# A change to a kernel

A Trainium2 kernel in raw Bass. Each change is traced through the code before it is run; then its result is given, and at the end why.

## The inputs

From the reference program:

~~~python
D_MODEL = 1024
BATCH = 1
SEQ = 1024
DEPTH = 1
DEC_BATCH = 8
DEC_SEQ = 1
PAST_LEN = 512
PAGE_SIZE = 128
HEAD_DIM = 64
DIL_GROUPS = ((128, 1), (512, 4), (2048, 16))
HEADS_PER_GROUP = 4
N_ATTN_HEADS = HEADS_PER_GROUP * len(DIL_GROUPS)
ATTN_W = N_ATTN_HEADS * HEAD_DIM
ATTN_OUT_W = HEADS_PER_GROUP * HEAD_DIM
STRIDE_STEPS = 128
CHUNK = 128
SG_GROUPS = 4
SG_GROUP_W = 128
SG_W = SG_GROUPS * SG_GROUP_W
D_FF = -(-8 * D_MODEL // (3 * 256)) * 256
IN_W = 3 * ATTN_W + 2 * SG_W + 2 * D_MODEL
EPS = 1e-6
SCALE = HEAD_DIM ** -0.5
NEG = -1e30
kernel_name = 'gated_dilated_attn_gmlp_decoder_step'
_drawn_inputs = setup_inputs
def setup_inputs(seed: int = 0) -> dict:
    key = jax.random.key(seed)
    ks = jax.random.split(key, 24)
    f32 = jnp.float32
    def nrm(k, shape, scale):
        return jax.random.normal(k, shape, f32) * scale
    def gain(k, shape):
        return 1.0 + 0.05 * jax.random.normal(k, shape, f32)
    cache_len = [min(w, PAST_LEN) for (w, _) in DIL_GROUPS]
    return {
        'x_prompt': nrm(ks[0], (BATCH, SEQ, D_MODEL), 1.0),
        'x_sample': nrm(ks[1], (DEC_BATCH, DEC_SEQ, D_MODEL), 1.0),
        'cache_win0': nrm(ks[2], (DEPTH, DEC_BATCH, cache_len[0], 2, HEADS_PER_GROUP, HEAD_DIM), 1.0),
        'cache_win1': nrm(ks[3], (DEPTH, DEC_BATCH, cache_len[1], 2, HEADS_PER_GROUP, HEAD_DIM), 1.0),
        'cache_win2': nrm(ks[4], (DEPTH, DEC_BATCH, cache_len[2], 2, HEADS_PER_GROUP, HEAD_DIM), 1.0),
        'g_mix_pre': gain(ks[5], (DEPTH, D_MODEL)),
        'g_mix_post': gain(ks[6], (DEPTH, D_MODEL)),
        'g_ffn_pre': gain(ks[7], (DEPTH, D_MODEL)),
        'g_ffn_post': gain(ks[8], (DEPTH, D_MODEL)),
        'w_in': nrm(ks[9], (DEPTH, D_MODEL, IN_W), D_MODEL ** -0.5),
        'ln_v_g': gain(ks[10], (DEPTH, SG_W)),
        'ln_v_b': nrm(ks[11], (DEPTH, SG_W), 0.02),
        'w_sg': nrm(ks[12], (DEPTH, SG_GROUPS, CHUNK, CHUNK), 0.5 * CHUNK ** -0.5),
        'b_sg': 1.0 + nrm(ks[13], (DEPTH, SG_GROUPS, CHUNK), 0.1),
        'w_proj_attn': nrm(ks[14], (DEPTH, ATTN_OUT_W, D_MODEL), ATTN_OUT_W ** -0.5),
        'w_proj_sg': nrm(ks[15], (DEPTH, SG_W, D_MODEL), SG_W ** -0.5),
        'w_out': nrm(ks[16], (DEPTH, D_MODEL, D_MODEL), D_MODEL ** -0.5),
        'w_gate': nrm(ks[17], (DEPTH, D_MODEL, D_FF), D_MODEL ** -0.5),
        'w_up': nrm(ks[18], (DEPTH, D_MODEL, D_FF), D_MODEL ** -0.5),
        'w_down': nrm(ks[19], (DEPTH, D_FF, D_MODEL), D_FF ** -0.5),
    }
def setup_inputs(seed=0):
    import zlib
    import numpy as np
    out = dict(_drawn_inputs(seed))
    spreads = {}
    factors = {'ln_v_b': 2.759}
    for name, (base, spread) in spreads.items():
        noise = np.random.default_rng([zlib.crc32(name.encode()), seed]).standard_normal(out[name].shape)
        drawn = base * np.exp(spread * noise) if base else spread * noise
        out[name] = __import__('jax').numpy.asarray(drawn.astype(out[name].dtype))
    for name, factor in factors.items():
        out[name] = (out[name] * factor).astype(out[name].dtype)
    return out
~~~

## The kernel

This version passes the check below. Parts that the changes do not touch are left out, as marked.

~~~python
from contextlib import ExitStack
import concourse.bass as bass
from concourse import mybir
ALU = mybir.AluOpType
ACT = mybir.ActivationFunctionType
F32 = mybir.dt.float32
F32R = mybir.dt.float32r
BF16 = mybir.dt.bfloat16
I32 = mybir.dt.int32
P = 128
D = 1024
KD = D // P
SEQ = 1024
NS = 8
NT = SEQ + NS
TG = NT // 3
HD = 64
SLOTS = 4
GROUPS = 3
AW = 768
# ... lines 21 to 27 left out
CKEYS = (128, 128, 32)
# ... lines 29 to 40 left out
FG = 4
# ... lines 42 to 50 left out
        self.eng, self.sem, self.n, self.term = eng, sem, 0, 0
# ... lines 52 to 63 left out
def build(nc, A, O):
    ctx = ExitStack()
    sem = lambda name: ctx.enter_context(nc.semaphore(name))
    base = (nc.sbuf_base + 31) // 32 * 32
    RB = KD * NT * 4
    R = [base + RB * i for i in range(5)]
    W = base + 5 * RB
    R4 = base + 4 * RB
    X = R4 + RB
    W = nc.sbuf_usable_end // 32 * 32 - 6 * 4096
    XEND = W
    def at(name, shape, dt, off):
        n = 4 if dt in (F32, F32R, I32) else 2
        for s in shape[1:]:
            n *= s
        assert off + n <= nc.sbuf_usable_end, (name, off, n)
        return nc.alloc_sbuf_tensor_at(name, shape, dt, offset=off), off + (n + 31) // 32 * 32
    with ctx:
# ... lines 82 to 84 left out
        h_hi, _ = at("h_hi", [P, KD, NT], F32R, R[0])
        h_lo, _ = at("h_lo", [P, KD, NT], F32R, R[1])
        xT, _ = at("xT", [P, KD, NT], F32, R[0])
        oa_hi, _o = at("oa_hi", [P, 2, NT], F32R, R[1])
        oa_lo, _o = at("oa_lo", [P, 2, NT], F32R, _o)
        pt, _o = at("pt", [P, 4, TG], F32, _o)
        f_hi, _ = at("f_hi", [P, KD, NT], F32R, R[1])
        mb, _ = at("mb", [P, KD, NT], F32, R[2])
        m_hi, _ = at("m_hi", [P, KD, NT], F32R, R[2])
        f_lo, _ = at("f_lo", [P, KD, NT], F32R, R[2])
        uv, _ = at("uv", [P, 8, NT], F32, R[3])
        ob_hi, _o = at("ob_hi", [P, 4, NT], F32R, R[3])
        ob_lo, _ = at("ob_lo", [P, 4, NT], F32R, _o)
        m_lo, _ = at("m_lo", [P, KD, NT], F32R, R[3])
        y2, _ = at("y2", [P, KD, NT], F32, R[3])
        g_pre, _o = at("g_pre", [P, D], F32, R[2])
        lnvg, _o = at("lnvg", [P, SGW], F32, _o)
        lnvb, _o = at("lnvb", [P, SGW], F32, _o)
        bsg, _o = at("bsg", [P, 4, P], F32, _o)
        wsg, _o = at("wsg", [P, 4, P], F32, _o)
        wsT, _o = at("wsT", [P, 4, P], F32, _o)
        vc, _o = at("vc", [P, 4, P], F32, _o)
        vt, _o = at("vt", [P, SGW], F32, _o)
        mixt, _o = at("mixt", [P, 4, P], F32, _o)
        w00, _o = at("w00", [NS, 8], F32, _o)
        vw, _o = at("vw", [NS, SGW], F32, _o)
        iot, _o = at("iot", [P, 256], I32, _o)
        iom, _o = at("iom", [P, 256], I32, _o)
        gpack, _o = at("gpack", [24, P], F32, _o)
        assert _o <= R[3]
        oaT, _o = at("oaT", [P, 2, NT], F32, R[3])
        pr, _o = at("pr", [P, 2, 1152], F32, _o)
        prT, _o = at("prT", [P, 9, P], F32, _o)
        qst, _o = at("qst", [P, 2, 2, GROUPS, P], F32, _o)
        otok, _o = at("otok", [P, 2, P], F32, _o)
        gt, _o = at("gt", [P, 2, TG], F32, _o)
        m_now, _o = at("m_now", [P, 4, P], BF16, _o)
        assert _o <= R[4]
        cv, _o = at("cv", [P, 24, 256], F32, R[3] + 2 * NT * 4)
        assert _o <= R[4]
        qk, _o = at("qk", [P, 6, NT], F32, R4)
        vtok, _o = at("vtok", [P, 25, P], F32, _o)
        kst, _ = at("kst", [P, 16, P], F32, _o)
        vT, VTO = at("vT", [P, GROUPS, NT], F32, _o)
        ga, _ = at("ga", [P, KD, NT], F32, R4)
        y1, _ = at("y1", [P, KD, NT], F32, R4)
        a_hi, _o = at("a_hi", [P, FG, NT], F32R, R4)
        a_lo, _ = at("a_lo", [P, FG, NT], F32R, _o)
        xin = [at(f"xin{i}", [P, D], F32, R4 + 4096 * i)[0] for i in range(8)]
        xins, _ = at("xins", [P, D], F32, X)
        m_main, _o = at("m_main", [P, 7, P], BF16, VTO)
        m_edge, _o = at("m_edge", [P, 32, 7], BF16, _o)
        m_far, _o = at("m_far", [P, 2, 256], BF16, _o)
        e_now, _o = at("e_now", [P, 32, 4], BF16, _o)
        ident, _o = at("ident", [P, P], F32, _o)
        ones, _o = at("ones", [P, P], F32, _o)
        gains, _o = at("gains", [P, 3, KD], F32, _o)
# ... lines 142 to 149 stand in the diff
        spT, _o = at("spT", [P, 6, 32], F32, _o)
# ... lines 151 to 156 stand in the diff
        xres, _ = at("xres", [P, D], F32, X)
        acc, _o = at("acc", [P, 3, TG], F32, X + 6 * TG * 4)
        diag, _o = at("diag", [P, 3, P], F32, _o)
        sq, _o = at("sq", [P, 2, TG], F32, _o)
        assert _o <= VTO, (_o, VTO)
        diag2, _ = at("diag2", [P, 3, P], F32, VTO)
        r2, _ = at("r2", [P, 3, TG], F32, X + 6 * TG * 4)
        yt, _ = at("yt", [P, 8, D], F32, R4)
        yts, _ = at("yts", [NS, D], F32, X)
        bank = [nc.alloc_psum_tensor(f"bank{i}", [P, 512], F32) for i in range(3)]
        psA = nc.alloc_psum_tensor("psA", [P, 512], F32)
        psB = nc.alloc_psum_tensor("psB", [P, 512], F32)
        psC = nc.alloc_psum_tensor("psC", [P, 512], F32)
        psT = [nc.alloc_psum_tensor(f"psT{i}", [P, 512], F32) for i in range(2)]
# ... lines 171 to 176 stand in the diff
        w_hi_s, w_lo_s = sem("w_hi_done"), sem("w_lo_done")
        full = [sem(f"bank_full{i}") for i in range(3)]
        free = [sem(f"bank_free{i}") for i in range(3)]
        dve_s, act_s, pool_s = sem("dve_step"), sem("act_step"), sem("pool_step")
        x_in = [sem(f"x_landed{i}") for i in range(9)]
        gpre_in, small_in, gains_in = sem("g_pre_landed"), sem("small_landed"), sem("gains_landed")
        ident_s, masks_s, gains_t, gains_s = sem("ident_done"), sem("masks_done"), sem("gains_turned"), sem("gains_done")
        x_sq, x_v, x_sd, x_g, x_h, x_t, x_hi, x_lo = [sem("x_" + s) for s in (
            "squared", "var", "sd", "gained", "scaled", "turned", "hi", "lo")]
        uv_s = sem("uv_copied")
        tril_s, ws_t, ws_c = sem("w_sg_masked"), sem("w_sg_turned"), sem("w_sg_copied")
        ln_u, ln_v, ln_t, ln_var, ln_sd, ln_n, ln_mix, ln_o, ln_hi, ln_lo, ln_w, ln_wt = [sem("ln_" + s) for s in (
            "gelu_u", "gelu_v", "turned", "var", "sd", "normalised", "mixed", "gated", "hi", "lo", "weighted", "wturned")]
        sgv_out = sem("sg_v_stored")
        kv_t, kv_d = sem("kv_turned"), sem("kv_stored")
        kv_c = [sem("kv_copied_act"), sem("kv_copied_dve")]
# ... lines 193 to 202 stand in the diff
        xr_in = [sem(f"x_again{i}") for i in range(9)]
        xr_t = sem("x_again_turned")
        xr_c = [sem("x_again_copied_act"), sem("x_again_copied_dve")]
        y1_s, y1_q, y1_a = sem("y1_copied"), sem("y1_squared"), sem("y1_summed")
        n_s, n_v, n_sd, n_d, n_b = [[sem(f"norm{i}_{name}") for i in range(3)] for name in ("sum", "var", "sd", "diag", "spread")]
        r2_s = sem("norm1_copied")
        iota_s, far_s = sem("iota_done"), sem("m_far_started")
        x1_t, x1_s, x1_q, x1_a = sem("x1_term"), sem("x1_done"), sem("x1_squared"), sem("x1_summed")
        f_t, f_h, f_l = sem("f_scaled"), sem("f_hi"), sem("f_lo")
        ff_sg, ff_h, ff_l = sem("ff_silu"), sem("ff_hi"), sem("ff_lo")
        y2_q, y2_a = sem("y2_squared"), sem("y2_sq_summed")
        z_t, z_turn, z_out = sem("z_term"), sem("z_turned"), sem("z_stored")
        z_s = [sem("z_done_dve"), sem("z_done_pool")]
        z_c = [sem("z_copied_act"), sem("z_copied_dve")]
        block = ctx.enter_context(nc.Block())
        tgc = [slice(TG * t, TG * t + TG) for t in range(3)]
        NOFF = (0, P, TG - P)
# ... lines 220 to 223 left out
        def _(sp):
            w_in = A["w_in"][0]
            def load_w(u, par, src, kc):
                if not isinstance(u, int) or u >= 2:
                    sp.wait_ge(w_lo_s, u - 1)
                sp.dma_start(w_raw[par][:].rearrange("p (k c) -> p k c", k=kc), src).then_inc(w_in_s[par], 16)
            xp = A["x_prompt"][0].rearrange("(t p) d -> t p d", p=P)
            xs = A["x_sample"].rearrange("b s d -> (b s) d")
            for t in range(8):
                sp.dma_start(xin[t][:], xp[t]).then_inc(x_in[t], 16)
                if t == 0:
                    sp.dma_start(g_pre[:], A["g_mix_pre"][0:1, :].broadcast_to([P, D])).then_inc(gpre_in, 16)
                if t in (2, 3):
                    load_w(t - 2, t - 2, chunks(w_in, 0, 8, U_COL + P * (t - 2), P), 8)
            sp.dma_start(xins[0:NS, :], xs).then_inc(x_in[8], 16)
            for j, n in enumerate(("g_mix_post", "g_ffn_pre", "g_ffn_post")):
                sp.dma_start(gpack[8 * j:8 * j + 8, :], A[n][0].rearrange("(k p) -> k p", p=P)).then_inc(gains_in, 16)
            sp.dma_start(lnvg[:], A["ln_v_g"][0:1, :].broadcast_to([P, SGW])).then_inc(small_in, 16)
            sp.dma_start(lnvb[:], A["ln_v_b"][0:1, :].broadcast_to([P, SGW])).then_inc(small_in, 16)
            sp.dma_start(bsg[:].rearrange("p g t -> p (g t)"),
                         A["b_sg"].rearrange("l g t -> l (g t)").broadcast_to([P, SGW])).then_inc(small_in, 16)
            sp.dma_start(wsg[:], A["w_sg"][0].rearrange("g t s -> t g s")).then_inc(small_in, 16)
# ... lines 246 to 257 left out
            def store_kv(pair):
                sp.wait_ge(kv_c[0], 6 * (pair + 1))
                sp.wait_ge(kv_c[1], 5 * (pair + 1))
                for g, name in enumerate(("kv_prompt_g0", "kv_prompt_g1", "kv_prompt_g2")):
                    for kv in range(2):
                        dst = O[name][0, 0, :, kv, 2 * pair:2 * pair + 2, :].rearrange("s h d -> s (h d)")
                        src = vtok if kv else kst
                        for half in ((0, 1) if g == 2 else (1,)):
                            for r in range(4):
                                if kv:
# ... lines 268 to 270 left out
                                if g == 0:
                                    sp.dma_start(dst[r:P:4, :], src[96:128, tile, :]).then_inc(kv_d, 16)
                                else:
                                    first = 512 * half if g == 2 else 0
                                    sp.dma_start(dst[first + r:first + 512:4, :], src[:, tile, :]).then_inc(kv_d, 16)
            load_qkv(0)
            for i in range(4):
                u = U0["pb"] + i
                load_w(u, u % 2, chunks(A["w_proj_sg"][0], 0, 4, 256 * i, 256), 4)
                if i == 1:
                    sp.wait_ge(ln_n, 9)
                    sp.dma_start(O["sg_v_sample"][0, :, 0, :], vt[0:NS, :]).then_inc(sgv_out, 16)
# ... lines 283 to 285 left out
                load_w(u, u % 2, chunks(w_in, 0, 8, GB_COL + P * i, P), 8)
            load_qkv(1)
            for i in range(4):
                u = U0["gb1"] + i
                load_w(u, u % 2, chunks(w_in, 0, 8, GB_COL + P * (4 + i), P), 8)
                if i == 1:
# ... lines 292 to 302 stand in the diff
                load_w(u, u % 2, chunks(w_in, 0, 8, GA_COL + P * i, P), 8)
                if i == 1:
# ... lines 305 to 316 stand in the diff
            for i in range(2):
                u = U0["pa"] + i
                load_w(u, u % 2, chunks(A["w_proj_attn"][0], 0, 2, 512 * i, 512), 2)
            def x_again(t):
                rows, dst = (P, xre[t]) if t < 8 else (NS, xres)
                sp.dma_start(dst[0:rows, :], xp[t] if t < 8 else xs).then_inc(xr_in[t], 16)
            for i in range(8):
                u = U0["wo"] + i
                load_w(u, u % 2, chunks(A["w_out"][0], 0, 8, P * i, P), 8)
                if i == 1:
                    sp.wait_ge(m_l, 24)
# ... lines 328 to 331 left out
            with sp.Fori(0, ROUNDS) as i:
# ... lines 333 to 346 left out
            for q, t in enumerate(Z_ORDER):
                sp.wait_ge(z_c[0], min(2 * q + 2, q + 6))
                if q >= 5:
                    sp.wait_ge(z_c[1], q - 4)
                dst, src = (yp[t], yt[:, t, :]) if t < 8 else (O["y_sample"].rearrange("b s d -> (b s) d"), yts[:])
                sp.dma_start(dst, src).then_inc(z_out, 16)
            sp.wait_ge(z_out, 144)
            sp.wait_ge(kv_d, 16 * 64)
            sp.wait_ge(s_out, 48)
            sp.wait_ge(sgv_out, 16)
        @block.tensor
        def _(pe):
            mm = nc.tensor.matmul
            def turn(out, in_):
                k = in_.shape[0]
                return nc.tensor.transpose(out, in_, ident[0:k, 0:k])
# ... lines 363 to 366 left out
            def job(m, par, b, tg, kc, width, hi, lo, out=None, wait=True, aside=None):
                if wait:
                    pe.wait_ge(free[tg], m + 1)
# ... lines 370 to 385 left out
            def pair(U, M, hi, lo, after_pair, before=None, aside={}):
                for n in range(6):
# ... lines 388 to 392 left out
                    if n >= 3:
                        pe.wait_ge(free[(n - 3) // 2], M + (n - 3) % 2 + 2)
                    elif after_pair:
                        pe.wait_ge(free[(n + 3) // 2], M - 2 + (n + 3) % 2 + 2)
                    else:
                        pe.wait_ge(free[n], M + 1)
                    job(M + j, (U + j) % 2, 0, tg, 8, P, hi, lo, bank[n % 3], wait=False, aside=aside.get(n))
            def after_pair(M):
                return lambda tg: pe.wait_ge(free[(3 + tg) // 2], M + (3 + tg) % 2 + 2)
# ... lines 402 to 406 left out
            def first_pair(tg):
                for j in range(2):
# ... lines 409 to 412 left out
                    if n >= 3:
                        pe.wait_ge(free[(n - 3) // 2], (n - 3) % 2 + 2)
                    job(j, j, 0, tg, 8, P, h_hi, h_lo, bank[n % 3], wait=False)
            for t in range(9):
                src, rows = (xin[t], P) if t < 8 else (xins, NS)
# ... lines 418 to 427 left out
            turn(psC[:, 0:24], gpack[:, :]).then_inc(gains_t, 1)
            pe.wait_ge(tril_s, 4)
            for g in range(4):
                ins = turn(psT[0][:, P * g:P * g + P], wsg[:, g, :])
            ins.then_inc(ws_t, 1)
            for tg in range(3):
                pe.wait_ge(free[tg], 3)
# ... lines 435 to 437 left out
            def kv_turns(pair):
                for tg in range(3):
                    pe.wait_ge(free[tg], M0[f"qkv{pair}"] + 10)
                n = 0
                tiles = []
                for g in range(GROUPS):
                    tiles += [vT[:, g, 512 * hh + r:512 * hh + 512:4] for hh in range(2) for r in range(4)]
                    if g == 0:
                        tiles.append(vT[:, 0, 384:512])
                lots = [tiles[4 * a:4 * a + 4] for a in range(7)]
                keys = [qk[:, 3 + g, 256 * r + 128:256 * r + 256] for g in range(2) for r in range(4)]
# ... lines 449 to 459 stand in the diff
                pe.wait_ge(ln_v, c + 1)
                if c == 0:
                    pe.wait_ge(ws_c, 1)
                for g in range(4):
                    ins = turn(psT[0][0:n, P * g:P * g + P], vc[:, g, 0:n])
                ins.then_inc(ln_t, 1)
            def ln_mixing(c):
                if c == 0:
                    pe.wait_ge(ws_c, 1)
                if c < 8:
                    pe.wait_ge(ln_n, c + 1)
                    if c:
                        pe.wait_ge(ln_o, c)
                    for g in range(4):
                        ins = mm(psA[:, P * g:P * g + P], vt[:, P * g:P * g + P], wsT[:, g, :], start=True, stop=True)
                else:
                    pe.wait_ge(ln_w, 1)
                    pe.wait_ge(ln_o, 8)
                    for g in range(4):
                        ins = turn(psA[:, P * g:P * g + NS], vw[:, P * g:P * g + P])
# ... lines 480 to 493 left out
            def attention(pair, U, M):
                def scores(i, n):
                    r, hh, e = 2 * i + n // 4, n // 2 % 2, n % 2
                    N, T = 16 * pair + 8 * i + n, 8 * pair + 4 * i + n // 2
# ... lines 498 to 524 left out
                def pv(i, n):
                    r, hh, e = 2 * i + n // 4, n // 2 % 2, n % 2
                    N = 16 * pair + 8 * i + n
# ... lines 528 to 540 left out
                def oturn(i, t):
# ... lines 542 to 544 left out
                    turn(psO[:, 384:512], otok[:, t % 2, :]).then_inc(at_ot, 1)
                def gates(i, n):
                    for c in gate_chunks(n):
                        q, k = c // KD, c % KD
                        if k == 0:
                            if q % 3 == 0:
                                pe.wait_ge(w_lo_s, U + 2 * i + q // 3 + 1)
                            pe.wait_ge(free[q % 3], M + 2 * i + q // 3 + 1)
                            pe.wait_ge(free[(q - 2) % 3], M + 2 * i + (q - 2) // 3 + 2)
# ... lines 554 to 557 left out
                pe.wait_ge(kv_c[0], 6 * (pair + 1))
                pe.wait_ge(kv_c[1], 5 * (pair + 1))
                pe.wait_ge(free[2], M + 1)
                with pe.Fori(0, 2) as i:
                    scores(i, 0)
                    gates(i, 0)
                    for n in range(1, 9):
                        if n < 8:
                            scores(i, n)
# ... lines 567 to 572 left out
                pe.wait_ge(at_oc, 8 * pair + 9)
                for tg in range(3):
                    pe.wait_ge(free[tg], M + 5)
            attention(0, U0["gb0"], M0["gb0"])
            for j in range(9):
                u = U0["qkv1"] + j
# ... lines 579 to 632 stand in the diff
                    for g in range(GROUPS):
                        ins = turn(psC[0:32, 288 + 8 * g:296 + 8 * g], sst[0:NS, 1, 32 * g:32 * g + 32])
                    ins.then_inc(s_rows, 1)
                elif j == 7 and tg == 0:
                    pe.wait_ge(s_pn, 1)
                    turn(psA[:, 0:32], ssr[:, 0:128])
                    turn(psA[:, 32:64], ssr[:, 128:256])
                    turn(psA[0:32, 64:96], ssr[:, 256:288])
                    for g in range(GROUPS):
                        ins = turn(psA[0:NS, 96 + 32 * g:128 + 32 * g], ssr[:, 288 + 8 * g:296 + 8 * g])
                    ins.then_inc(s_pt, 1)
                elif j == 7 and tg == 1:
                    pe.wait_ge(s_ptc, 3)
                    pe.wait_ge(sv_in, 16 * 24)
                    first = True
                    for g in range(GROUPS):
                        for p in range(2):
                            out = psB[:, 16 * p:16 * p + 16].rearrange("k (n e) -> k n e", e=2)
                            w = spT[0:NS, 3 + g, :].rearrange("k (n s) -> k n s", s=4)[:, :, 2 * p:2 * p + 2]
                            mm(out, svt[:, g, 1, P * p:P * p + P], w, start=first, stop=False, skip_group_check=True)
                            first = False
                    for kk in range(24):
                        n, g = kk // 3, kk % 3
                        ck = CKEYS[g]
                        for p in range(2):
                            ins = mm(psB[:, 16 * p + 2 * n:16 * p + 2 * n + 2], cv[0:ck, kk, P * p:P * p + P],
                                     spT[0:ck, g, 4 * n + 2 * p:4 * n + 2 * p + 2], start=False,
                                     stop=(kk == 23 and p == 1), skip_group_check=True)
                    ins.then_inc(s_pv, 1)
# ... lines 662 to 664 left out
            for j in range(2):
                u = U0["pa"] + j
                unit(u, M0["pa"] + 4 * j, u % 2, 2, oa_hi, oa_lo, before=lambda tg: pe.wait_ge(oa_s, tg + 1))
            def x_turn(t):
                src, rows = (xre[t], P) if t < 8 else (xres, NS)
# ... lines 670 to 676 left out
            for j in range(WT):
# ... lines 678 to 681 left out
                unit(u, M0["wo"] + j, u % 2, 8, m_hi, m_lo, after=after,
                     before=(lambda tg: pe.wait_ge(m_l, 21 + tg + 1)) if j == 0 else None)
# ... lines 684 to 714 left out
            def ffn_round(i):
                first = isinstance(i, int)
# ... lines 717 to 720 left out
                for j in range(2 if first else 0, 2 * FG):
                    unit(U0["ffn"] + 12 * i + j, M0["ffn"] + 16 * i + j, j % 2, 8, f_hi, f_lo,
                         before=after_pair(M0["ffn"]) if first and j == 2 else None)
                for j in range(4):
                    unit(U0["ffn"] + 12 * i + 8 + j, M0["ffn"] + 16 * i + 8 + 2 * j, j % 2, 4, a_hi, a_lo,
                         before=(lambda tg: pe.wait_ge(ff_l, 12 * i + 9 + tg + 3)) if j == 0 else None)
# ... lines 727 to 750 left out
            def z_turn_tile(q, ks=range(KD)):
                t = Z_ORDER[q]
                rows = P if t < 8 else NS
# ... lines 754 to 772 left out
        def by4(ps, n=P):
            return ps[:, :].rearrange("p (k n) -> p k n", k=4)[:, :, 0:n]
        @block.scalar
        def _(act):
            fn = nc.scalar.activation
            act.sem_inc(at_c0, 1)
            act.sem_inc(at_oc, 1)
            def split(u, par, m_used):
# ... lines 781 to 783 left out
                fn(w_hi[par][:], w_raw[par][:], ACT.Copy).then_inc(w_hi_s, 1)
            def split_in(u0, per, i, j, m_used):
                u = u0 + j + 2
                par = u % 2
                if isinstance(i, int):
                    u += per * i
                    if u < UNITS:
                        split(u, par, m_used)
                    return
                act.wait_ge(w_in_s[par], 16 * (u // 2 + 1) + 8 * per * i)
                act.wait_ge(full[2], m_used)
                fn(w_hi[par][:], w_raw[par][:], ACT.Copy).then_inc(w_hi_s, 1)
            def square(t):
                src, rows = (xin[t], P) if t < 8 else (xins, NS)
                act.wait_ge(x_in[t], 16)
                if t >= 6:
                    act.wait_ge(x_sq, t - 5)
                fn(uv[0:rows, 2 + t % 6, 0:D], src[0:rows, :], ACT.Square, accum_out=stat[0:rows, t:t + 1]).then_inc(x_sq, 1)
            def x_high(t):
                n = P if t < 8 else NS
# ... lines 804 to 811 stand in the diff
            for t in range(9):
                if 0 < t < 8:
                    square(t + 1)
                rows = P if t < 8 else NS
                act.wait_ge(x_v, t + 1)
                fn(stat[0:rows, 18 + t:19 + t], stat[0:rows, 9 + t:10 + t], ACT.Sqrt).then_inc(x_sd, 1)
                if t == 0:
                    square(1)
                if t:
                    x_high(t - 1)
                if t == 1:
                    split(0, 0, None)
                if t == 2:
                    split(1, 1, None)
# ... lines 826 to 838 stand in the diff
                        act.wait_ge(full[tg], 2 * i + j + 1)
                        fn(uv[:, 2 * i + j, tgc[tg]], bank[tg][:, 0:TG], ACT.Copy).then_inc(free[tg], 1)
                    split_in(0, 2, i, j, 2 * i + j + 1)
            def qkv_copy(pair, j, tg):
                act.wait_ge(full[tg], M0[f"qkv{pair}"] + j + 1)
                src = bank[tg][:, 0:TG]
                n = TG // 4 if tg < 2 else (SEQ - 2 * TG) // 4
                last = []
                if j < 6:
                    out = qk[:, j, 0:SEQ].rearrange("p (r i) -> p r i", r=4)[:, :, TG // 4 * tg:TG // 4 * tg + n]
                    a = fn(out, src[:, 0:4 * n].rearrange("p (i r) -> p r i", r=4), ACT.Copy)
                else:
                    a = fn(vT[:, j - 6, TG * tg:TG * tg + 4 * n], src[:, 0:4 * n], ACT.Copy)
                if tg == 2:
                    a.then_inc(act_s, 1)
                    a = fn(sqkv[:, pair, j, :], src[:, 4 * n:TG], ACT.Copy)
                    act.wait_ge(act_s, 9 * pair + j + 1)
                a.then_inc(free[tg], 1)
            def kv_copy(pair):
                for a in range(0, 11, 2):
# ... lines 859 to 865 stand in the diff
                if c:
                    act.wait_ge(ln_t, c)
                fn(vc[:, :, 0:n], uv[:, 4:8, cols], ACT.Gelu_apprx_tanh).then_inc(ln_v, 1)
                fn(uv[:, 0:4, cols], uv[:, 0:4, cols], ACT.Gelu_apprx_tanh).then_inc(ln_u, 1)
            for tg in range(3):
                act.wait_ge(free[tg], M0["qkv0"] + 1)
            gelus(0)
            for j in range(9):
                n = P if j < 8 else NS
                rows = n
                qkv_copy(0, j, 0)
                act.wait_ge(ln_var, j + 1)
                fn(stat[0:rows, 40:41], stat[0:rows, 39:40], ACT.Sqrt).then_inc(ln_sd, 1)
                qkv_copy(0, j, 1)
                qkv_copy(0, j, 2)
                act.wait_ge(ln_o, j + 1)
                fn(ob_hi[:, :, P * j:P * j + n], mixt[:, :, 0:n], ACT.Copy).then_inc(ln_hi, 1)
                if j < 8:
                    gelus(j + 1)
                split_in(U0["qkv0"], 0, 0, j, M0["qkv0"] + j + 1)
            kv_copy(0)
            act.wait_ge(sgv_out, 16)
            with act.Fori(0, 2) as i:
                for j in range(2):
                    for b in range(2):
                        for tg in range(3):
                            m = 4 * i + 2 * j + b
                            act.wait_ge(full[tg], M0["pb"] + m + 1)
                            fn(mb[:, m, tgc[tg]], bank[tg][:, 0:TG], ACT.Copy, scale=0.5).then_inc(free[tg], 1)
                    split_in(U0["pb"], 2, i, j, M0["pb"] + 4 * i + 2 * j + 2)
            def attention(pair, U, M):
# ... lines 897 to 901 left out
                def copy0(i, n):
                    N = 16 * pair + 8 * i + n
                    act.wait_ge(at_t0, N + 1)
                    act.wait_ge(at_pv, N + 1)
                    fn(prT[:, 0:4, :], by4(psT[0]), ACT.Copy).then_inc(at_c0, 1)
                def ocopy(i, t):
# ... lines 908 to 910 left out
                    fn(out[:, t % 2, bass.ds(2 * i + t // 2, 1), :].rearrange("p o i -> p (o i)"), psO[:, 384:512],
                       ACT.Copy).then_inc(at_oc, 1)
                def gate(i, q):
# ... lines 914 to 916 left out
                    fn(gt[:, q % 2, :], gbank[q % 2][:, 0:TG], ACT.Tanh, scale=0.5).then_inc(free[q % 3], 1)
# ... lines 918 to 1049 left out
            for q, t in enumerate(Z_ORDER):
                dst, rows = (yt[:, t, :], P) if t < 8 else (yts[:], NS)
                act.wait_ge(z_turn, q + 1)
                for a in range(2 if q < 5 else 1):
                    fn(dst[:, 512 * a:512 * a + 512], psZ[q][a][0:rows, :], ACT.Copy).then_inc(z_c[0], 1)
        @block.vector
        def _(dve):
            v = nc.vector
            st = Steps(dve, dve_s)
            for tg in range(3):
                dve.sem_inc(free[tg], 1)
# ... lines 1061 to 1081 left out
            for t in range(9):
                src, rows = (xin[t], P) if t < 8 else (xins, NS)
                dve.wait_ge(x_sq, t + 1)
                v.tensor_scalar(stat[0:rows, 9 + t:10 + t], stat[0:rows, t:t + 1], 1.0 / D, EPS, ALU.mult, ALU.add
                                ).then_inc(x_v, 1)
                dve.wait_ge(x_sd, t + 1)
                st.link(v.reciprocal(stat[0:rows, 27 + t:28 + t], stat[0:rows, 18 + t:19 + t]))
                dve.wait_ge(x_g, t + 1)
                v.tensor_scalar(src[0:rows, :], src[0:rows, :], stat[0:rows, 27 + t:28 + t], None, ALU.mult).then_inc(x_h, 1)
# ... lines 1091 to 1097 left out
            v.tensor_scalar(m_far[:, 1, :], iom[:], 0.0, NEG, ALU.is_gt, ALU.mult).then_inc(far_s, 1)
            with dve.Fori(0, 4) as i:
                for j in range(2):
                    lo_in(0, 2, i, j)
            def kv_copy(pair):
                if pair:
                    dve.wait_ge(kv_d, 16 * 32)
# ... lines 1105 to 1111 stand in the diff
                dve.wait_ge(ln_t, c + 1)
                st.link(v.bn_stats(stat[0:n, 30:36], psT[0][0:n, :]))
                st.link(v.bn_aggr(stat[0:n, 36:38], stat[0:n, 30:36]))
                v.tensor_scalar(stat[0:n, 39:40], stat[0:n, 37:38], EPS, None, ALU.add).then_inc(ln_var, 1)
                dve.wait_ge(ln_sd, c + 1)
# ... lines 1117 to 1119 left out
                st.link(v.tensor_scalar(vt[0:n, :], psT[0][0:n, :], stat[0:n, 36:37], stat[0:n, 41:42], ALU.subtract, ALU.mult))
                st.link(v.tensor_tensor(vt[0:n, :], vt[0:n, :], lnvg[0:n, :], ALU.mult))
                v.tensor_tensor(vt[0:n, :], vt[0:n, :], lnvb[0:n, :], ALU.add).then_inc(ln_n, 1)
                dve.wait_ge(ln_n, c + 1)
                if c == 8:
                    for g in range(4):
                        st.link(v.tensor_scalar(vw[:, P * g:P * g + P], vt[0:NS, P * g:P * g + P], w00[:, g:g + 1],
                                                w00[:, 4 + g:5 + g], ALU.mult, ALU.add))
# ... lines 1128 to 1131 left out
                if c < 8:
                    st.link(v.tensor_tensor(mixt[:], by4(psA), bsg[:], ALU.add))
                    v.tensor_tensor(mixt[:], mixt[:], uv[:, 0:4, cols], ALU.mult).then_inc(ln_o, 1)
                else:
                    v.tensor_tensor(mixt[:, :, 0:n], by4(psA, n), uv[:, 0:4, cols], ALU.mult).then_inc(ln_o, 1)
# ... lines 1137 to 1146 left out
            def attention(pair, U, M):
                def maxima(i, n):
                    r, hh = 2 * i + n // 4, n // 2 % 2
                    N, s_ = 16 * pair + 8 * i + n, n % 2
# ... lines 1151 to 1170 left out
                    v.tensor_scalar(stat[:, 48 + s_:49 + s_], mx[0], mx[1], -SCALE, ALU.max, ALU.mult).then_inc(at_m, 1)
# ... lines 1172 to 1180 left out
                def gated(i, q):
                    G = 12 * pair + 6 * i + q
                    part = mb[:, bass.ds(4 * pair + 2 * i + q // 3, 1), tgc[q % 3]].rearrange("p o t -> p (o t)")
                    dve.wait_ge(free[q % 3], M + 2 * i + q // 3 + 2)
                    v.scalar_tensor_tensor(part, gt[:, q % 2, :], 1.0, part, ALU.add, ALU.mult).then_inc(at_gu, 1)
                    if q % 3 == 2:
                        lo_in(U, 2, i, q // 3)
                def outputs(i, n):
                    N, T = 16 * pair + 8 * i + n, 8 * pair + 4 * i + n // 2
# ... lines 1190 to 1214 left out
            st.link(v.memset(qz[:], 0.0))
            for p in range(2):
                for e in range(2):
                    hd = slice(HD * e, HD * e + HD)
                    st.link(v.tensor_copy(qz[hd, p, :, :, e], sqkv[hd, p, 0:3, :]))
            dve.sem_inc(s_qz, 1)
# ... lines 1221 to 1241 stand in the diff
                    st.link(v.tensor_copy(ssr[:, 0:288], psC[0:32, 0:288]))
                    st.link(v.tensor_tensor(ssr[:, 288:312], psC[0:32, 288:312], smask[:].rearrange("p g n -> p (g n)"), ALU.add))
                    st.link(v.reduce_max(stat[0:32, 55:56], ssr[:, 0:312], mybir.AxisListType.X))
                    v.tensor_scalar(stat[0:32, 53:54], stat[0:32, 55:56], -SCALE, None, ALU.mult).then_inc(s_ssr, 1)
                    dve.wait_ge(s_exp, 1)
                    st.link(v.reciprocal(stat[0:32, 56:57], stat[0:32, 54:55]))
                    v.tensor_scalar(ssr[:, 0:312], ssr[:, 0:312], stat[0:32, 56:57], None, ALU.mult).then_inc(s_pn, 1)
                if j == 7:
                    dve.wait_ge(s_pt, 1)
                    v.tensor_copy(spT[:, 0:2, :].rearrange("p g n -> p (g n)"), psA[:, 0:64]).then_inc(s_ptc, 1)
                    v.tensor_copy(spT[0:32, 2, :], psA[0:32, 64:96]).then_inc(s_ptc, 1)
                    v.tensor_copy(spT[0:NS, 3:6, :].rearrange("p g n -> p (g n)"), psA[0:NS, 96:192]).then_inc(s_ptc, 1)
                lo_in(U0["ga"], 0, 0, j)
            dve.wait_ge(s_pv, 1)
            for e in range(2):
                hd = slice(HD * e, HD * e + HD)
                v.tensor_copy(oaT[hd, :, SEQ:NT], psB[hd, 0:32].rearrange("d (p n e) -> d p n e", p=2, e=2)[:, :, :, e]
                              ).then_inc(s_oa, 1)
            for tg in range(3):
# ... lines 1261 to 1275 stand in the diff
                n = P if t < 8 else NS
                dve.wait_ge(xr_t, t + 1)
                v.tensor_copy(xT[:, 4:8, P * t:P * t + n], by4(psT[1], n)).then_inc(xr_c[1], 1)
            dve.wait_ge(gains_s, 1)
            for j in range(WT):
                for tg in range(3):
# ... lines 1282 to 1286 left out
            def head(phase, tg):
                ps = (psT[0] if phase == 0 else psC)[:, 0:3]
                var = cols[phase][0]
                dve.wait_ge(n_s[phase], tg + 1)
                if phase == 2:
                    st.link(v.tensor_tensor(var, ps, r2c[tg], ALU.mult))
                    st.link(v.tensor_tensor(var, var, r2c[tg], ALU.mult))
                    ps = var
                v.tensor_scalar(var, ps, 1.0 / D, EPS, ALU.mult, ALU.add).then_inc(n_v[phase], 1)
# ... lines 1296 to 1308 left out
            def apply(tg, at_step={}):
                dve.wait_ge(n_b[0], tg + 1)
                for m in range(KD + 2):
                    k = 8 * tg + m
                    if m < KD:
                        if k >= 3:
                            dve.wait_ge(x1_a, k - 2)
                        v.scalar_tensor_tensor(nt_[:, k % 3, :], y1[:, m, tgc[tg]], gains[:, 0, m:m + 1],
                                               psR[tg % 2][:, 0:TG], ALU.mult, ALU.mult).then_inc(x1_t, 1)
                    if m in at_step:
                        at_step[m]()
                    if m >= 2:
# ... lines 1321 to 1324 left out
                        else:
                            dve.wait_ge(x1_a, k)
                            v.tensor_tensor(acc[:, tg, :], acc[:, tg, :], nt_[:, k % 3, :], ALU.add).then_inc(x1_a, 1)
# ... lines 1328 to 1366 left out
            def ffn_round(i):
                first = isinstance(i, int)
# ... lines 1369 to 1420 left out
            for q in range(5, 9):
                t = Z_ORDER[q]
                dst, rows = (yt[:, t, :], P) if t < 8 else (yts[:], NS)
# ... lines 1424 to 1426 left out
        def _(pool):
# ... lines 1428 to 1434 left out
            for t in range(9):
                src, rows = (xin[t], P) if t < 8 else (xins, NS)
# ... lines 1437 to 1457 left out
            def queries(pair):
# ... lines 1459 to 1555 left out
def kernel(**inputs):
# ... lines 1557 to 1565 left out
    for name, shape in _OUTS:
        O[name] = nc.dram_tensor(f"out_{name}", shape, F32, kind="ExternalOutput").ap()
# ... lines 1568 to 1570 left out
~~~

## The check

Each version is built for the chip and then run in the instruction-level simulator with its race detector on. The run must end, and the outputs must be finite and agree with the reference within bounds. A version can fail by a data race, a semaphore race, a deadlock, NaN or inf, wrong values, a read of memory that it has not written, or a refusal by the build. The simulator fills memory that was never written with NaN and refuses most reads of bytes that still belong to an earlier tile.

## Change 1, to the kernel above

~~~diff
--- before.py
+++ after.py
@@ -142,8 +142,9 @@
         sqkv, _o = at("sqkv", [P, 2, 9, NS], F32, _o)
         stat, _o = at("stat", [P, 64], F32, _o)
         assert _o <= XEND, (_o, XEND)
-        kraw, _o = at("kraw", [P, 4, 256], F32, X)
-        kcT, _o = at("kcT", [P, 2, 256], F32, _o)
+        kraw, _o = at("kraw", [P, 2, 256], F32, X)
+        qb, _o = at("qb", [P, 2, 256], F32, _o)
+        kq, _o = at("kq", [P, 2, 256], F32, _o)
         qz, _o = at("qz", [P, 2, 3, NS, 2], F32, _o)
         sst, _o = at("sst", [P, 2, 96], F32, _o)
         ssr, _o = at("ssr", [32, 320], F32, _o)
@@ -151,6 +152,7 @@
         smask, _o = at("smask", [32, 3, NS], F32, _o)
         svt, _o = at("svt", [NS, 3, 2, 256], F32, _o)
         assert _o <= VTO, (_o, VTO)
+        qtok, _ = at("qtok", [NS, GROUPS, 256], F32, VTO)
         nt_, _o = at("nt_", [P, 3, TG], F32, X)
         sg, _ = at("sg", [P, NT], F32, _o)
         xre = [at(f"xre{i}", [P, D], F32, R[1] + 4096 * i)[0] for i in range(8)]
@@ -171,6 +173,7 @@
         psR = [psA, psB]
         Z_ORDER = (3, 4, 0, 1, 2, 5, 6, 7, 8)
         psZ = [psT, bank[0:2], psT, bank[0:2], psT, bank[0:2], [bank[2], psB], [psC, psT[0]], [psT[1], psA]]
+        psK = psT + psR
         psX = [psT, psR]
         gbank, psO = bank[0:2], bank[2]
         w_in_s = [sem(f"w_landed{i}") for i in range(2)]
@@ -193,10 +196,10 @@
         at_q, at_s, at_m, at_p, at_t0, at_t1, at_c0, at_c1, at_pv, at_o, at_ot, at_oc, at_g, at_gu = [sem("at_" + s) for s in (
             "query", "scores", "max", "probs", "turned0", "turned1", "copied0", "copied1", "pv", "otok", "oturned",
             "ocopied", "tanh", "gated")]
-        sk_in = [sem(f"k_cache_landed{i}") for i in range(4)]
+        sk_in, sq_in = [[sem(f"{name}{i}") for i in range(2)] for name in ("k_cache_landed", "s_query_landed")]
         sv_in = sem("v_cache_landed")
-        s_qz, s_kt, s_kc, s_sc, s_self, s_sst, s_rows, s_ssr, s_exp, s_pn, s_pt, s_ptc, s_pv, s_oa, s_nt, s_nc, s_out = [
-            sem("s_" + s) for s in ("queries", "k_turned", "k_copied", "scores", "self", "scores_out", "rows", "rows_out",
+        s_qz, s_kq, s_sc, s_self, s_sst, s_rows, s_ssr, s_exp, s_pn, s_pt, s_ptc, s_pv, s_oa, s_nt, s_nc, s_out = [
+            sem("s_" + s) for s in ("queries", "k_times_q", "scores", "self", "scores_out", "rows", "rows_out",
                                     "exp", "probs", "probs_turned", "probs_out", "pv", "o_out", "new_turned", "new_out",
                                     "new_stored")]
         oa_h, oa_s, m_t, m_h, m_l, ga_s = sem("oa_hi"), sem("oa_lo"), sem("m_sum"), sem("m_hi"), sem("m_lo"), sem("ga_tanh")
@@ -292,11 +295,12 @@
                     store_kv(1)
             def load_k(kk):
                 n, g = kk // 3, kk % 3
-                ck, first = CKEYS[g], 0
+                ck = CKEYS[g]
                 rows = A[f"cache_win{g}"][0, n].rearrange("(s r) k h d -> s r k (h d)", r=DIL[g])[:, 0]
-                if kk >= 4:
-                    sp.wait_ge(s_kt, kk - 3)
-                sp.dma_start(kraw[0:ck, kk % 4, :], rows[:, 0, :]).then_inc(sk_in[kk % 4], 16)
+                if kk >= 2:
+                    sp.wait_ge(s_kq, kk - 1)
+                sp.dma_start(kraw[0:ck, kk % 2, :], rows[:, 0, :]).then_inc(sk_in[kk % 2], 16)
+                sp.dma_start(qb[0:ck, kk % 2, :], qtok[n:n + 1, g, :].broadcast_to([ck, 256])).then_inc(sq_in[kk % 2], 16)
                 sp.dma_start(cv[0:ck, kk, :], rows[:, 1, :]).then_inc(sv_in, 16)
             for i in range(8):
                 u = U0["ga"] + i
@@ -305,12 +309,10 @@
                     sp.wait_ge(at_oc, 17)
                     sp.wait_ge(at_gu, 26)
                     sp.wait_ge(kv_d, 16 * 64)
-                    for kk in range(8):
+                    sp.wait_ge(s_nc, 5)
+                if 1 <= i < 7:
+                    for kk in range(4 * i - 4, 4 * i):
                         load_k(kk)
-                elif 1 < i < 6:
-                    for kk in range(4 * i, 4 * i + 4):
-                        load_k(kk)
-            sp.wait_ge(s_nc, 3)
             for g in range(GROUPS):
                 sp.dma_start(O[f"kv_sample_g{g}"][0, :, 0].rearrange("b k h d -> b (k h d)"),
                              svt[:, g].rearrange("b k c -> b (k c)")).then_inc(s_out, 16)
@@ -449,11 +451,10 @@
                 keys += [qk[:, 5, 256 * r + 128 * hh:256 * r + 128 * hh + 128] for hh in range(2) for r in range(4)]
                 lots += [keys[4 * a:4 * a + 4] for a in range(4)]
                 for a, lot in enumerate(lots):
-                    before = (6 if a % 2 == 0 else 5) * pair + a // 2
-                    if before:
-                        pe.wait_ge(kv_c[a % 2], before)
+                    if a >= 4:
+                        pe.wait_ge(kv_c[a % 2], (6 if a % 2 == 0 else 5) * pair + a // 2 - 1)
                     for b, src in enumerate(lot):
-                        ins = turn(psT[a % 2][:, P * b:P * b + P], src)
+                        ins = turn(psK[a % 4][:, P * b:P * b + P], src)
                     ins.then_inc(kv_t, 1)
             def ln_turn(c):
                 n = P if c < 8 else NS
@@ -579,54 +580,27 @@
                 unit(u, M0["qkv1"] + j, u % 2, 8, h_hi, h_lo)
             kv_turns(1)
             attention(1, U0["gb1"], M0["gb1"])
-            def k_turn(kk):
-                ck = CKEYS[kk % 3]
-                pe.wait_ge(sk_in[kk % 4], 16 * (kk // 4 + 1))
-                if kk >= 2:
-                    pe.wait_ge(s_kc, kk - 1)
-                for p in range(2):
-                    ins = turn(psT[kk % 2][:, ck * p:ck * p + ck], kraw[0:ck, kk % 4, P * p:P * p + P])
-                ins.then_inc(s_kt, 1)
-            def k_scores(kk):
-                n, g = kk // 3, kk % 3
-                ck = CKEYS[g]
-                pe.wait_ge(s_kc, kk + 1)
-                if kk == 0:
-                    pe.wait_ge(s_qz, 1)
-                for p in range(2):
-                    c = 32 * g + 4 * n + 2 * p
-                    ins = mm(psA[0:ck, c:c + 2], kcT[:, kk % 2, ck * p:ck * p + ck], qz[:, p, g, n, :], start=True, stop=True)
-                ins.then_inc(s_sc, 1)
             def sample_step(j, tg):
                 if j == 0 and tg == 0:
                     for g in range(GROUPS):
-                        for kv in range(2):
-                            for p in range(2):
+                        for p in range(2):
+                            for kv in range(2):
                                 c = 256 * kv + P * p
-                                ins = turn([psA, psB, psC][g][0:NS, c:c + P], sqkv[:, p, 3 + 3 * kv + g, :])
+                                turn([psA, psB, psC][g][0:NS, c:c + P], sqkv[:, p, 3 + 3 * kv + g, :])
+                            c = 256 * (g % 2) + P * p
+                            ins = turn(psT[g // 2][0:NS, c:c + P], sqkv[:, p, g, :])
                     ins.then_inc(s_nt, 1)
-                if j < 6:
-                    if tg == 0:
-                        k_turn(4 * j)
-                        k_turn(4 * j + 1)
-                    elif tg == 1:
-                        if j == 0:
-                            pe.wait_ge(s_nc, 3)
-                        k_scores(4 * j)
-                        k_scores(4 * j + 1)
-                        k_turn(4 * j + 2)
-                        k_turn(4 * j + 3)
-                    else:
-                        k_scores(4 * j + 2)
-                        k_scores(4 * j + 3)
                 elif j == 6 and tg == 0:
+                    pe.wait_ge(s_nc, 5)
+                    pe.wait_ge(s_qz, 1)
                     for g in range(GROUPS):
                         for p in range(2):
                             out = psB[0:NS, 32 * g:32 * g + 32].rearrange("k (n s) -> k n s", s=4)[:, :, 2 * p:2 * p + 2]
                             ins = mm(out, sqkv[:, p, 3 + g, :], qz[:, p, g], start=True, stop=True)
                     ins.then_inc(s_self, 1)
                 elif j == 6 and tg == 1:
-                    pe.wait_ge(s_sst, 3)
+                    pe.wait_ge(s_sst, 1)
+                    pe.wait_ge(s_sc, 24)
                     turn(psC[0:32, 0:128], sst[:, 0, 0:32])
                     turn(psC[0:32, 128:256], sst[:, 0, 32:64])
                     turn(psC[0:32, 256:288], sst[0:32, 0, 64:96])
@@ -804,8 +778,8 @@
                 act.wait_ge(x_t, t + 1)
                 for a in range(2):
                     fn(h_hi[:, 4 * a:4 * a + 4, P * t:P * t + n], by4(psX[t % 2][a], n), ACT.Copy).then_inc(x_hi, 1)
-            def first_copies(tg):
-                for j in range(2):
+            def first_copies(tg, js=(0, 1)):
+                for j in js:
                     act.wait_ge(full[tg], j + 1)
                     fn(uv[:, j, tgc[tg]], bank[(2 * tg + j) % 3][:, 0:TG], ACT.Copy).then_inc(free[tg], 1)
             square(0)
@@ -826,13 +800,14 @@
                 if t in (5, 8):
                     first_copies(t // 3 - 1)
             x_high(8)
+            first_copies(2, [0])
+            split_in(0, 2, 0, 0, 1)
+            first_copies(2, [1])
+            split_in(0, 2, 0, 1, 2)
             act.wait_ge(gains_t, 1)
             fn(gains[:, :, :].rearrange("p a k -> p (a k)"), psC[:, 0:24], ACT.Copy).then_inc(gains_s, 1)
             act.wait_ge(ws_t, 1)
             fn(wsT[:, :, :].rearrange("p g t -> p (g t)"), psT[0][:, :], ACT.Copy).then_inc(ws_c, 1)
-            first_copies(2)
-            split_in(0, 2, 0, 0, 1)
-            split_in(0, 2, 0, 1, 2)
             with act.Fori(1, 4) as i:
                 for j in range(2):
                     for tg in range(3):
@@ -859,7 +834,7 @@
                     act.wait_ge(kv_t, 11 * pair + a + 1)
                     n = 1 if a == 6 else 4
                     out = vtok[:, 4 * a:4 * a + n] if a < 7 else kst[:, 4 * (a - 7):4 * (a - 7) + 4]
-                    fn(out, by4(psT[0])[:, 0:n], ACT.Copy).then_inc(kv_c[0], 1)
+                    fn(out, by4(psK[a % 4])[:, 0:n], ACT.Copy).then_inc(kv_c[0], 1)
             def gelus(c):
                 n = P if c < 8 else NS
                 cols = slice(P * c, P * c + n)
@@ -1105,7 +1080,7 @@
                 for a in range(1, 11, 2):
                     dve.wait_ge(kv_t, 11 * pair + a + 1)
                     out = vtok[:, 4 * a:4 * a + 4] if a < 7 else kst[:, 4 * (a - 7):4 * (a - 7) + 4]
-                    v.tensor_copy(out, by4(psT[1])).then_inc(kv_c[1], 1)
+                    v.tensor_copy(out, by4(psK[a % 4])).then_inc(kv_c[1], 1)
             dve.wait_ge(small_in, 96)
             for c in range(9):
                 n = P if c < 8 else NS
@@ -1221,21 +1196,26 @@
             dve.wait_ge(s_nt, 1)
             for g in range(GROUPS):
                 v.tensor_copy(svt[:, g].rearrange("b k c -> b (k c)"), [psA, psB, psC][g][0:NS, :]).then_inc(s_nc, 1)
-            def k_copy(kk):
-                ck = CKEYS[kk % 3]
-                dve.wait_ge(s_kt, kk + 1)
+            v.tensor_copy(qtok[:, 0:2, :].rearrange("b g c -> b (g c)"), psT[0][0:NS, :]).then_inc(s_nc, 1)
+            v.tensor_copy(qtok[:, 2, :], psT[1][0:NS, 0:256]).then_inc(s_nc, 1)
+            def k_scores(kk):
+                n, g = kk // 3, kk % 3
+                ck = CKEYS[g]
+                dve.wait_ge(sk_in[kk % 2], 16 * (kk // 2 + 1))
+                dve.wait_ge(sq_in[kk % 2], 16 * (kk // 2 + 1))
                 if kk >= 2:
                     dve.wait_ge(s_sc, kk - 1)
-                v.tensor_copy(kcT[:, kk % 2, 0:2 * ck], psT[kk % 2][:, 0:2 * ck]).then_inc(s_kc, 1)
+                v.tensor_tensor(kq[0:ck, kk % 2, :], kraw[0:ck, kk % 2, :], qb[0:ck, kk % 2, :], ALU.mult).then_inc(s_kq, 1)
+                dve.wait_ge(s_kq, kk + 1)
+                v.tensor_reduce(sst[0:ck, 0, 32 * g + 4 * n:32 * g + 4 * n + 4],
+                                kq[0:ck, kk % 2, :].rearrange("p (s d) -> p s d", d=HD), mybir.AxisListType.X, ALU.add
+                                ).then_inc(s_sc, 1)
             for j in range(8):
                 if j < 6:
                     for kk in range(4 * j, 4 * j + 4):
-                        k_copy(kk)
+                        k_scores(kk)
                 if j == 6:
-                    dve.wait_ge(s_sc, 24)
                     dve.wait_ge(s_self, 1)
-                    v.tensor_copy(sst[:, 0, 0:64], psA[:, 0:64]).then_inc(s_sst, 1)
-                    v.tensor_copy(sst[0:32, 0, 64:96], psA[0:32, 64:96]).then_inc(s_sst, 1)
                     v.tensor_copy(sst[0:NS, 1, :], psB[0:NS, 0:96]).then_inc(s_sst, 1)
                     dve.wait_ge(s_rows, 1)
                     dve.wait_ge(masks_s, 2)
@@ -1261,15 +1241,21 @@
                 dve.wait_ge(oa_h, tg + 1)
                 v.tensor_tensor(oa_lo[:, :, tgc[tg]], oaT[:, :, tgc[tg]], oa_hi[:, :, tgc[tg]].bitcast(F32), ALU.subtract
                                 ).then_inc(oa_s, 1)
-            for k in range(24):
+            def merge_product(k):
                 m, tg = k // 3, k % 3
-                a, b = pt[:, 2 * (k % 2), :], pt[:, 2 * (k % 2) + 1, :]
                 dve.wait_ge(full[tg], M0["pa"] + m + 1)
                 if k >= 2:
                     dve.wait_ge(m_l, k - 1)
-                v.scalar_tensor_tensor(a, ga[:, m, tgc[tg]], 1.0, bank[tg][:, 0:TG], ALU.add, ALU.mult).then_inc(free[tg], 1)
+                v.scalar_tensor_tensor(pt[:, 2 * (k % 2), :], ga[:, m, tgc[tg]], 1.0, bank[tg][:, 0:TG], ALU.add, ALU.mult
+                                       ).then_inc(free[tg], 1)
+            merge_product(0)
+            for k in range(24):
+                m, tg = k // 3, k % 3
+                if k < 23:
+                    merge_product(k + 1)
                 dve.wait_ge(free[tg], M0["pa"] + m + 2)
-                v.scalar_tensor_tensor(b, a, 0.5, mb[:, m, tgc[tg]], ALU.mult, ALU.add).then_inc(m_t, 1)
+                v.scalar_tensor_tensor(pt[:, 2 * (k % 2) + 1, :], pt[:, 2 * (k % 2), :], 0.5, mb[:, m, tgc[tg]], ALU.mult, ALU.add
+                                       ).then_inc(m_t, 1)
                 if k % 12 == 11:
                     lo_in(U0["pa"], 0, 0, k // 12)
             def x_copy(t):
~~~

### Trace

1. Hunks in diff order.
 - SBUF: `kraw` shrinks to 2 slots, `kcT` goes, `qb` and `kq` come; `qtok` is placed at `VTO`.
 - `psK = psT + psR` names four PSUM banks; `sk_in` has 2 entries, `sq_in` is new, `s_kt`/`s_kc` become `s_kq`.
 - SP: `load_k` is two-deep and broadcasts `qtok` into `qb`; the `s_nc` wait moves to i == 1 and becomes 5; loads are 4 per unit for i = 1..6.
 - PE: `kv_turns` rotates over `psK`; the K turns and score matmuls go; query turns go into `psT`.
 - ACT: `first_copies(2)` and two splits move ahead of the gains and `wsT` copies; `kv_copy` reads `psK`.
 - DVE: `kv_copy` reads `psK`; two `qtok` copies; product and reduction replace the K copies; the merge is pipelined by one.

2. Space at `X`. Before: 1024 + 512 floats. After: 512 + 512 + 512. Both are 1536, so `qz`, `sst` and the rest keep their offsets. `qtok` takes 3·256·4 = 3072 bytes from `VTO`. `m_main` (1792), `m_edge` (448) and `m_far` (1024) cover 3264 bytes there, so `ident` and `e_now` survive. Are the masks dead? The copies follow `dve.wait_ge(s_nt, 1)`, which PE raises after attention(1) and its `pe.wait_ge(at_oc, 8 * pair + 9)`, that is 17. The last attention output has then been copied, so its scores are past masking.

3. Query turns. `c = 256 * (g % 2) + P * p`, bank `psT[g // 2]`: g=0 at 0/128, g=1 at 256/384 of `psT[0]`, g=2 at 0/128 of `psT[1]`. `then_inc(s_nt, 1)` sits on the last turn, and the Trainium skill's TensorE page says matmuls complete in program order. The two copies read exactly these columns, bringing `s_nc` to 5. PE's next writes to `psB` and `psC` follow `pe.wait_ge(s_nc, 5)` at j == 6, and `psA` at j == 7 follows `s_pn`. These banks are covered.

4. K loop. kk=0,1 load slots 0,1 with no `s_kq` wait; kk=2 waits `s_kq` ≥ 1 (product 0 done reading slot 0); kk=12 waits 11; kk=23 waits 22. DVE waits `sk_in` and `sq_in` ≥ 16·(kk//2+1), and only one DMA per semaphore is in flight. The product waits `s_sc` ≥ kk−1 before reusing `kq`; the reduction waits `s_kq` ≥ kk+1. Column 32g+4n+s matches the old 32g+4n+2p+e. PE reads 128 rows for g = 0,1 and 32 for g = 2, exactly those written, after `s_sc` ≥ 24. The query broadcast repeats a source, which the skill's DMA page allows; a zero partition step on an SBUF source is not stated separately.

5. Could SP and DVE lock? DVE at j needs loads 4j..4j+3, issued at i = j+1 after weight load i = j+1, whose wait needs the low split from DVE j−3. The split at DVE j needs weight i = j+2, issued after K loads up to 4j+3, whose last wait is `s_kq` ≥ 4j+2, raised earlier in the same j. The `s_nc` ≥ 5 wait at i == 1 comes after the weights of units 0 and 1 are issued, so PE can reach its turns. No cycle. The removed final `s_nc` wait is subsumed by that one on SP.

6. ACT reorder. `first_copies(2, [0])` waits `full[2]` ≥ 1, then `split_in(0,2,0,0,1)` refills parity 0; PE issues (tg 2, j 0) last for unit 0, so its weights are free. `first_copies(2, [1])` does the same for parity 1. PE's `ws_t` needs nothing from the delayed copies, and `ln_turn(0)` still waits `ws_c`.

7. Merge. `merge_product(k+1)` waits `m_l` ≥ k, so item k−1 has released both halves of that `pt` slot; its `m_t` came one trip earlier. Product 0 is issued before the loop and trip 0 issues product 1, then waits `free[0]` ≥ M0+2 from product 0. Trip 11 issues product 12 with m=4 from unit 1, whose low split came at ga j=7. Trip 23 issues no product. Order holds.

8. `kv_turns` rotation. a=4 waits `kv_c[0]` ≥ 6·pair+1 (lot 0 copied, bank `psT[0]`); a=9 waits `kv_c[1]` ≥ 5·pair+3 (lots 1,3,5; bank 1 last held 5); a=10 waits `kv_c[0]` ≥ 6·pair+4 (lots 0,2,4,6; bank 2 last held 6). Reuse inside one call is right.

9. What of the first lots, a < 4, which now wait on nothing? Pair 1: attention(0) already waited `kv_c` 6 and 5 and `at_oc` 9, so all four banks are idle. Pair 0: `psB` was last used for turning x, long drained. `psT[0]` was last read by DVE for c = 8 before `ln_n`, and `ln_mixing(8)` waits `ln_w`, later on DVE.

10. That leaves `psT[1]`, like `psB` last used for turning x, and `psA` in pair 0, written by lot 2. `ln_mixing(8)` does `turn(psA[:, P * g:P * g + NS], ...)`, and DVE reads it with `v.tensor_tensor(mixt[:, :, 0:n], by4(psA, n), ...).then_inc(ln_o, 1)`, making `ln_o` 9. Does PE know of that 9? The mixing waits only `ln_o` ≥ 8. `kv_turns(0)` opens with `free[tg]` ≥ M0+10; those come from ACT's `qkv_copy(0, 8, tg)`, issued before ACT's `act.wait_ge(ln_o, j + 1)` with j = 8. So `free` carries only `ln_o` ≥ 8.

11. Before the change lot 2 went to `psT[0]` and waited `kv_c[0]` ≥ 1; ACT raises that after its `ln_o` 9 wait. The diff drops this wait and in the same hunk sends lot 2 to `psA`. Lots 0 and 1 have no wait either, so lot 2's turns are unordered against DVE's read of the same bank and partitions. The skill's PSUM page counts a TensorE write beside a VectorE read of one bank × quadrant as a collision. The call site of `kv_turns(0)` is left out; the old form had no visible use for an `ln_o` 9 wait there.

12. Forecast: the sample path, the reorder and the merge close on their waits. The fault expected first is `psA` in `kv_turns(0)`, lot 2, racing DVE's last gating read. Remaining doubt is an unseen wait before that call.

Verdict before the run: it fails with a data race (chance of passing: 27 in 100).

### Result

The version was refused by the build.

~~~text
ValueError: Cannot broadcast partition dimension for SBTensorHandle or PSumTensorHandle
  line 1554, in kernel: build(nc, A, O)
  line 226, in build: @block.sync
  line 315, in _: load_k(kk)
  line 303, in load_k: sp.dma_start(qb[0:ck, kk % 2, :], qtok[n:n + 1, g, :].broadcast_to([ck, 256])).then_inc(sq_in[kk % 2], 16)
~~~

## Trying a fix

The build stops in `load_k` at line 303: `qtok[n:n + 1, g, :].broadcast_to([ck, 256])` asks one SBUF partition to stand for ck partitions, and the message refuses a partition broadcast of an SBTensorHandle. Change 1 set this off when it added the `qb` load. Step 4 accepted it because a DMA source may repeat, and left the partition step of an SBUF source open. The broadcasts that already built, such as `g_mix_pre`, read DRAM. A repair can give the same rows as a DRAM source, stored fully before they are read. `y_sample` has NS rows of 1024 columns and is filled only at the end, so its first 768 columns can carry `qtok` until then. One store after `s_nc` reaches 5, followed by a wait for its 16, supplies all 24 loads. No other printed broadcast has an SBUF source.

~~~diff
--- before.py
+++ after.py
@@ -198,5 +198,5 @@
             "ocopied", "tanh", "gated")]
         sk_in, sq_in = [[sem(f"{name}{i}") for i in range(2)] for name in ("k_cache_landed", "s_query_landed")]
-        sv_in = sem("v_cache_landed")
+        sv_in, sq_out = sem("v_cache_landed"), sem("s_query_stored")
         s_qz, s_kq, s_sc, s_self, s_sst, s_rows, s_ssr, s_exp, s_pn, s_pt, s_ptc, s_pv, s_oa, s_nt, s_nc, s_out = [
             sem("s_" + s) for s in ("queries", "k_times_q", "scores", "self", "scores_out", "rows", "rows_out",
@@ -294,4 +294,5 @@
                 if i == 1:
                     store_kv(1)
+            q_rows = O["y_sample"].rearrange("b s d -> (b s) d")
             def load_k(kk):
                 n, g = kk // 3, kk % 3
@@ -301,5 +302,5 @@
                     sp.wait_ge(s_kq, kk - 1)
                 sp.dma_start(kraw[0:ck, kk % 2, :], rows[:, 0, :]).then_inc(sk_in[kk % 2], 16)
-                sp.dma_start(qb[0:ck, kk % 2, :], qtok[n:n + 1, g, :].broadcast_to([ck, 256])).then_inc(sq_in[kk % 2], 16)
+                sp.dma_start(qb[0:ck, kk % 2, :], q_rows[n:n + 1, 256 * g:256 * g + 256].broadcast_to([ck, 256])).then_inc(sq_in[kk % 2], 16)
                 sp.dma_start(cv[0:ck, kk, :], rows[:, 1, :]).then_inc(sv_in, 16)
             for i in range(8):
@@ -311,4 +312,6 @@
                     sp.wait_ge(kv_d, 16 * 64)
                     sp.wait_ge(s_nc, 5)
+                    sp.dma_start(q_rows[:, 0:AW], qtok[:].rearrange("n g c -> n (g c)")).then_inc(sq_out, 16)
+                    sp.wait_ge(sq_out, 16)
                 if 1 <= i < 7:
                     for kk in range(4 * i - 4, 4 * i):
~~~

The source is now a DRAM row, the form that `g_mix_pre` uses, and the `sq_out` wait orders the store before every read. The final `y_sample` store follows DVE's `sq_in` waits through the later stages. One semaphore is added, while change 1 had removed one on balance. Reading an output tensor back is a small risk. The larger one is the race of steps 10 and 11 on `psA`, which this build error hid and this patch leaves; only an unseen wait would prevent it. Chance of passing: 27 in 100.

The patched version failed with a data race.

~~~text
PsumBankConflict: PSUM bank conflict (core 0): DVE READ(psA) and the earlier PE WRITE(psA) both use PSUM bank 3, partitions 0-31, and nothing orders them: the earlier instruction is PE instruction #1385 and engine DVE is only synchronized with PE instructions through #1373. Two engines may not access one 2048-byte PSUM bank within the same 32-partition quadrant at the same time, reads included and whether or not their bytes overlap (here partitions 0-127 on PE and 0-127 on DVE): the bank is one single-ported RAM per partition and the hardware does not arbitrate. On trn2 the NEFF runs to completion and NRT reports TRAINIUM_NC_ERROR_TYPE_PSUM_COLLISION (NRT_EXEC_COMPLETED_WITH_ERR, code 1004), a colliding read can return corrupted data and a colliding Activation or DVE write is mostly dropped; measured for every pairing of a PE write, an Activation read or write and a DVE read or write in one block, clean across quadrants and across banks. Order the two with a semaphore wait, or put them on different banks. (neuron-cc's scheduler fences such pairs, in a pass concourse does not run; Til
~~~

### A second try, on top of the first

The first fault is gone, as the build now accepts the query loads; the fault that it hid shows, as steps 10 and 11 foretold. DVE is ordered after PE only through #1373, which fits the last turn of `ln_mixing(8)`. Counting on by turns, lot 0 is #1374 to #1377 and lot 1 #1378 to #1381, so #1385 is the last turn of lot 2 into `psA`. That count is likely, since the call site is left out. DVE's read is the `by4(psA, n)` product that raises `ln_o` to 9. Change 1 dropped lot 2's `kv_c[0]` wait, which had implied that count. A repair can hold lot 2 for `ln_o` at 9. Placing the wait at a == 2 leaves lots 0 and 1 free and covers lot 3.

~~~diff
--- before.py
+++ after.py
@@ -455,4 +455,6 @@
                 lots += [keys[4 * a:4 * a + 4] for a in range(4)]
                 for a, lot in enumerate(lots):
+                    if a == 2:
+                        pe.wait_ge(ln_o, 9)
                     if a >= 4:
                         pe.wait_ge(kv_c[a % 2], (6 if a % 2 == 0 else 5) * pair + a // 2 - 1)
~~~

`ln_o` reaches 9 only when DVE's last product has finished reading `psA`, so lot 2 comes after it. PE has by then issued all that this product needs, so the wait cannot close a cycle, and in pair 1 it holds already. Lot 0 uses a bank that step 9 found idle, and lot 1 uses `psT[1]`, last used for turning x. What remains is what the run had not reached: the read back of `y_sample`, the sample scores and the merge. Their counts close on the printed lines. Chance of passing: 82 in 100.

The patched version passed the check.

The last run confirms both repairs together. The first repair was also run alone: the build accepted it, and the run then met the race. The second was not run without the first, and the patched version was not run on a chip. They cure the faults for the check: the store and its wait supply a DRAM source, and the `ln_o` wait orders lot 2. Given up are lot 2's overlap with DVE's last product and SP's free running until the store lands. The instruction count in the second try rested on a left-out call site.

## Why change 1 failed

Two rules decide, the first for the refusal and the second for the race that the refusal hid. From the builder's message: `broadcast_to` does not repeat the partition dimension of an SBUF or PSUM tensor. From the race message and the Trainium skill's PSUM page: a TensorE write and a VectorE read of one bank × quadrant need an order between them. Before the change no query was broadcast from SBUF, and the K tiles were turned on PE; lot 2 went to `psT[0]` behind a `kv_c[0]` wait.

On a chip. The build refuses this version, so no program exists and nothing reaches a chip.

The trace in hindsight. Step 4 met the deciding line and closed it wrongly. It said that the query broadcast "repeats a source, which the skill's DMA page allows; a zero partition step on an SBUF source is not stated separately". That a DMA may read an element more than once does not license `broadcast_to` on an SBUF partition. The open half was then left, and step 12 judged the sample path by its waits alone. `qtok` comes from `at`, while the other printed broadcasts on SP start from DRAM; that difference marked the new operand form.

Steps 10 and 11 hold: the first try's run met the `psA` race, and the patched version closes it with `pe.wait_ge(ln_o, 9)` at a == 2. Step 12 ranked that race first, although a build refusal is met before any race. The verdict was right that the version fails but wrong in naming a data race as its first fault.

To carry over. When a change adds a broadcast whose source is an SBUF tensor, check whether the repeated dimension is dim 0, the partition; this builder refuses that, and a DRAM copy with a completion wait before the reads passed. When a change moves a write to another PSUM bank and drops its wait, look for the last use of the new bank by another engine, read or write, and for a wait that still covers it.
